# A change to a kernel

A Trainium2 kernel in raw Bass. Each change is traced through the code before it is run; then its result is given, and at the end why.

## The inputs

From the reference program:

~~~python
D_MODEL = 1024
BATCH = 1
SEQ = 256
DEPTH = 2
N_HEADS = 8
HEAD_DIM = 64
ATTN_WIDTH = 512
ROPE_DIM = 16
ROPE_THETA = 500000.0
IDX_HEADS = 8
IDX_DIM = 32
IDX_ROPE_DIM = 8
TOPK_MAX = 256
Q_BLOCK = 128
POOL_GROUPS = 4
POOL_GROUP_DIM = 128
POOL_WIDTH = 512
POOL_WINDOWS = (2, 4, 8, 16)
D_FF = 2816
N_EXPERTS = 8
TOP_K_EXPERTS = 2
D_FF_EXPERT = 3584
N_DENSE = (DEPTH + 1) // 2
N_MOE = DEPTH // 2
EPS = 1e-6
IN_SPLIT_SIZES = (ATTN_WIDTH, ATTN_WIDTH, ATTN_WIDTH, IDX_HEADS * IDX_DIM, IDX_DIM, IDX_HEADS, POOL_WIDTH, D_MODEL, D_MODEL)
IN_WIDTH = 4392
kernel_name = 'hybrid_dsa_pool_moe_block'
_drawn_inputs = setup_inputs
def setup_inputs(seed: int = 0) -> dict:
    key = jax.random.key(seed)
    ks = jax.random.split(key, 20)
    def nrm(k, shape, scale):
        return jax.random.normal(k, shape, jnp.float32) * scale
    return {
        'x': nrm(ks[0], (BATCH, SEQ, D_MODEL), 1.0),
        'mix_norm': 1.0 + nrm(ks[1], (DEPTH, D_MODEL), 0.02),
        'w_in': nrm(ks[2], (DEPTH, D_MODEL, IN_WIDTH), D_MODEL ** -0.5),
        'q_norm': 1.0 + nrm(ks[3], (DEPTH, HEAD_DIM), 0.02),
        'k_norm': 1.0 + nrm(ks[4], (DEPTH, HEAD_DIM), 0.02),
        'w_pool': nrm(ks[5], (DEPTH, POOL_GROUPS, POOL_GROUP_DIM, POOL_GROUP_DIM), POOL_GROUP_DIM ** -0.5),
        'pool_scale': 1.0 + nrm(ks[6], (DEPTH, POOL_WIDTH), 0.1),
        'w_attn_proj': nrm(ks[7], (DEPTH, ATTN_WIDTH, D_MODEL), ATTN_WIDTH ** -0.5),
        'w_pool_proj': nrm(ks[8], (DEPTH, POOL_WIDTH, D_MODEL), POOL_WIDTH ** -0.5),
        'w_out': nrm(ks[9], (DEPTH, D_MODEL, D_MODEL), D_MODEL ** -0.5),
        'ffn_norm': 1.0 + nrm(ks[10], (DEPTH, D_MODEL), 0.02),
        'dense_w1': nrm(ks[11], (N_DENSE, D_MODEL, D_FF), D_MODEL ** -0.5),
        'dense_w3': nrm(ks[12], (N_DENSE, D_MODEL, D_FF), D_MODEL ** -0.5),
        'dense_w2': nrm(ks[13], (N_DENSE, D_FF, D_MODEL), D_FF ** -0.5),
        'moe_router': nrm(ks[14], (N_MOE, D_MODEL, N_EXPERTS), D_MODEL ** -0.5),
        'moe_w1': nrm(ks[15], (N_MOE, N_EXPERTS, D_MODEL, D_FF_EXPERT), D_MODEL ** -0.5),
        'moe_w3': nrm(ks[16], (N_MOE, N_EXPERTS, D_MODEL, D_FF_EXPERT), D_MODEL ** -0.5),
        'moe_w2': nrm(ks[17], (N_MOE, N_EXPERTS, D_FF_EXPERT, D_MODEL), D_FF_EXPERT ** -0.5),
    }
def setup_inputs(seed=0):
    import zlib
    import numpy as np
    out = dict(_drawn_inputs(seed))
    spreads = {}
    factors = {'q_norm': 4.132, 'k_norm': 2.883}
    for name, (base, spread) in spreads.items():
        noise = np.random.default_rng([zlib.crc32(name.encode()), seed]).standard_normal(out[name].shape)
        drawn = base * np.exp(spread * noise) if base else spread * noise
        out[name] = __import__('jax').numpy.asarray(drawn.astype(out[name].dtype))
    for name, factor in factors.items():
        out[name] = (out[name] * factor).astype(out[name].dtype)
    return out
~~~

## The kernel

This version passes the check below. Parts that the changes do not touch are left out, as marked.

~~~python
from contextlib import ExitStack
import numpy as np
import concourse.bass as bass
from concourse import mybir
F32 = mybir.dt.float32
FR = mybir.dt.float32r
I32 = mybir.dt.int32
U32 = mybir.dt.uint32
ALU = mybir.AluOpType
ACT = mybir.ActivationFunctionType
AX = mybir.AxisListType
P = 128
D = 1024
S = 256
TT = S // P
KC = D // P
# ... lines 17 to 24 left out
E = 8
FFE = 3584
# ... lines 27 to 31 left out
SLOTS = 4
LOOK = SLOTS
LEAD = 2
FULL = 2048
HALF = 1024
NB_D = FF // 256
NB_E = FFE // 512
KC_D = FF // P
KC_E = FFE // P
# ... lines 41 to 43 left out
MIX_CHUNKS = 2 + 2 * len(ZCOL) + 4 + 4
DENSE0 = MIX_CHUNKS
LAYER1 = DENSE0 + 2 * NB_D + KC_D
MOE0 = LAYER1 + MIX_CHUNKS
JOB_CHUNKS = 4 * NB_E + KC_E
NJ = 12
C_ID, C_TRI, C_NEG, C_IOTA, C_ONE = 0, 128, 256, 384, 512
C_COS, C_SIN, C_COSI, C_SINI = 640, 656, 672, 680
C_END = 688
# ... lines 53 to 59 left out
def build(nc, A, out):
    with ExitStack() as ctx:
        def sb(name, shape, dt=F32, where=ctx):
            return where.enter_context(nc.sbuf_tensor(name, shape, dt))
        def sem(name):
            return ctx.enter_context(nc.semaphore(name))
        cst = sb("shape_constants", [P, C_END])
# ... lines 67 to 77 left out
        X = sb("x_residual", [P, TT, D])
        hThi = sb("hT_hi", [P, KC, S], FR)
        hTlo = sb("hT_lo", [P, KC, S], FR)
        ident = cst[:, C_ID:C_ID + P]
# ... lines 82 to 122 left out
        moe = ExitStack()
        raw7 = sb("w_raw_7", [P, FULL], F32, moe)
        raw456 = sb("w_raw_456", [P, 3, FULL], F32, moe)
        raw8 = [raw[:, k] for k in range(4)] + [raw456[:, k] for k in range(3)] + [raw7[:]]
        xrhi = sb("x_rows_hi", [P, TT, D], FR, moe)
        xrlo = sb("x_rows_lo", [P, TT, D], FR, moe)
        hehi, helo = hThi[:, :, 0:P], hTlo[:, :, 0:P]
        hidMhi = sb("hiddenM_hi", [P, KC_E, P], FR, moe)
        hidMlo = sb("hiddenM_lo", [P, KC_E, P], FR, moe)
# ... lines 132 to 138 stand in the diff
        rowc = sb("row_picked", [P, 2, TT, E], F32, moe)
        rowf = sb("row_of_choice_f", [P, 2 * TT], F32, moe)
        rowu = sb("row_of_choice", [P, 2 * TT], U32, moe)
        picke = sb("overflow_experts", [P, NJ - E, E], F32, moe)
        lg = sb("router_logits", [P, TT, E], F32, moe)
        v8 = sb("router_top", [P, TT, 8], F32, moe)
        ix8 = sb("router_index", [P, TT, 8], U32, moe)
        ixf = sb("router_index_f", [P, TT, 8], F32, moe)
        m0 = sb("mask_first", [P, TT, E], F32, moe)
        m1 = sb("mask_second", [P, TT, E], F32, moe)
        pr = sb("gate_probs", [P, 4, TT], F32, moe)
        pm = sb("slot_of_token", [P, TT, E], F32, moe)
        ov = sb("overflow", [P, 4, E], F32, moe)
        tmp8 = sb("routing_tmp", [P, TT, E], F32, moe)
        tabf = sb("job_table_f", [P, 16], F32, moe)
        tabi = sb("job_table", [P, 16], I32, moe)
        moe.close()
        late = ExitStack()
        sb("late_raws", [P, 4, FULL], F32, late)
        xg = sb("x_slot_rows", [P, D], F32, late)
        ysb = sb("y_slot_rows", [P, D], F32, late)
# ... lines 160 to 166 stand in the diff
        bank = [ctx.enter_context(nc.psum_tensor(f"bank{i}", [P, 512], F32)) for i in range(8)]
        s_x = sem("x_loaded")
        s_cst = sem("constants_loaded")
        s_par = sem("params_loaded")
# ... lines 171 to 173 left out
        s_ld = [sem(f"chunk_loaded{i}") for i in range(2 * SLOTS)]
        s_hi = sem("chunk_hi")
        s_lo = sem("chunk_lo")
        s_use = sem("chunk_used")
# ... lines 178 to 235 left out
        s_sel = sem("select_ready")
        s_g = sem("gather_done")
        s_ghi = sem("gather_hi")
        s_glo = sem("gather_lo")
        s_xz = sem("slots_filled")
# ... lines 241 to 244 left out
        s_ys = sem("y_slots_stored")
        s_yg = [sem(f"y_rows_gathered_{j}") for j in range(2 * TT)]
        m_si = sem("moe_silu_done")
        m_hm = sem("moe_hidden_done")
        m_ft = sem("moe_hiddenT_done")
# ... lines 250 to 256 stand in the diff
        s_out = sem("out_stored")
        block = ctx.enter_context(nc.Block())
        @block.sync
        def _(sp):
            def load(c, parts, dyn=0):
                if not (isinstance(dyn, int) and c < SLOTS):
                    sp.wait_ge(s_lo, dyn * SLOTS + (c - SLOTS + 1))
                for dst, src in parts:
                    sp.dma_start(dst, src).then_inc(s_ld[c % SLOTS], 16)
            def k_halves(c, w, rows, col, width):
                t = raw[:, c % SLOTS, 0:4 * width].rearrange("p (k n) -> p k n", n=width)
                v = w[rows:rows + 512, col:col + width].rearrange("(k p) n -> p k n", p=P)
                return [(t[:, 0:2], v[:, 0:2]), (t[:, 2:4], v[:, 2:4])]
            def up_pair(c, w1, w3, half, col):
                t = raw[:, c % SLOTS, :].rearrange("p (k n) -> p k n", n=512)
# ... lines 272 to 274 left out
            def down_row(c, w2, row):
                t = raw[:, c % SLOTS, 0:HALF]
                return [(t[:, 512 * j:512 * j + 512], w2[row, 512 * j:512 * j + 512]) for j in range(2)]
            def mixer_loads(l, c):
                w = A["w_in"][l]
# ... lines 280 to 286 stand in the diff
                        if l == 0:
# ... lines 288 to 293 stand in the diff
                        load(c, k_halves(c, A[name][l], 0, 512 * nh, 512))
                        c += 1
                for h in range(2):
                    for nh in range(2):
                        load(c, k_halves(c, A["w_out"][l], 512 * h, 512 * nh, 512))
                        c += 1
            sp.dma_start(cst[:], A["consts"]).then_inc(s_cst, 16)
            sp.dma_start(X[:], A["x"][0].rearrange("(t p) d -> p t d", p=P)).then_inc(s_x, 16)
# ... lines 302 to 313 left out
            def up_chunk(m, e, g):
# ... lines 315 to 317 left out
                for j in range(2):
                    sp.dma_start(t[:, 2 * j:2 * j + 2], v[:, 2 * j:2 * j + 2]).then_inc(s_ld[m % 8], 16)
            def down_chunk(m, e, g):
                sp.dma_start(raw8[m % 8][:, 0:HALF], w2[bass.ds(e * FFE + g * 512 + (m % 4) * P, P), :]
                             ).then_inc(s_ld[m % 8], 32)
            def group(load_chunk, i, e, first, g, more=0):
                for k in range(4):
                    sp.wait_ge(s_lo, i * JOB_CHUNKS + more + (MOE0 + first + k - 8 + 1))
                    load_chunk(first + k, e, g)
            def job_loads(i, e):
# ... lines 328 to 331 left out
                sp.wait_ge(s_xsc, 2 * TT * 16)
                sp.wait_ge(s_g, i * 2 + 2)
                sp.dma_start(xg[:], xslot[bass.ds(i * P + P, P), :]).then_inc(s_xg, 16)
# ... lines 335 to 338 left out
            def store_y(i):
                sp.wait_ge(m_y, i * 2 + (LEAD + 2))
                sp.dma_start(yslot[bass.ds(i * P, P), :], ysb[:]).then_inc(s_ys, 16)
# ... lines 342 to 345 left out
            for m in range(8):
                if m < 4:
                    sp.wait_ge(s_lo, MOE0 + m - SLOTS + 1)
                elif m == 4:
                    sp.wait_ge(s_xd, 6)
                elif m == 7:
                    sp.wait_ge(s_ms, 4)
                up_chunk(m, 0, m // 4)
            with sp.Fori(0, E - 1) as i:
                job_loads(i, i)
                next_job(i, i + 1)
            sp.wait_ge(s_tab, 1)
            njobs = sp.value_load(tabi[0:1, 15:16], min_val=E, max_val=NJ - 1)
            with sp.Fori(E - 1, njobs) as i:
                e = sp.value_load(tabi[0:1, bass.ds(i, 1)], min_val=0, max_val=E - 1)
                job_loads(i, e)
# ... lines 362 to 378 stand in the diff
                if l:
                    pool.wait_ge(s_xd, 4)
                pool.dma_start(band[:], A["pool_band"]).then_inc(s_pool[0], 16)
# ... lines 382 to 388 stand in the diff
                    if c == 0:
# ... lines 390 to 400 stand in the diff
            steps = [0]
            def chain(ins):
                steps[0] += 1
                ins.then_inc(s_act, 1)
                act.wait_ge(s_act, steps[0])
            def split(c, n, dyn=0):
                act.wait_ge(s_ld[c % SLOTS], dyn * 32 + 32 * (c // SLOTS + 1))
                if not (isinstance(dyn, int) and c < SLOTS):
                    act.wait_ge(s_use, dyn * SLOTS + (c - SLOTS + 1))
                act.activation(whi[:, c % SLOTS, 0:n], raw[:, c % SLOTS, 0:n], ACT.Copy).then_inc(s_hi, 1)
            def split_m(m, n, dyn):
                act.wait_ge(s_ld[m % 8], dyn * 32 + 32 * (m // 8 + 1 + (MOE0 // SLOTS if m % 8 < 4 else 0)))
                act.wait_ge(s_use, dyn * 8 + (MOE0 + m - SLOTS + 1))
                act.activation(whi[:, m % SLOTS, 0:n], raw8[m % 8][:, 0:n], ACT.Copy).then_inc(s_hi, 1)
            def ahead(c):
                split(c + LOOK, chunk_words(c + LOOK) if c + LOOK < MOE0 else FULL)
            def hT_hi(te, scale0, js=range(4)):
                for j in js:
                    act.wait_ge(s_tr, 4 * te + j + 1)
                    if scale0 is None:
                        act.activation(hThi[:, 2 * j:2 * j + 2, :], bank[j][:].rearrange("p (k t) -> p k t", t=S),
                                       ACT.Copy).then_inc(s_thi, 1)
# ... lines 423 to 428 left out
            def norm(k):
                if k:
                    act.wait_ge(s_xd, 2 * k)
                for t in range(TT):
                    act.activation(xs[:, t, :], X[:, t, :], ACT.Square, accum_out=st[:, 0, t:t + 1]).then_inc(s_sq, 1)
                act.wait_ge(s_ms, k + 1)
                act.activation(st[:, 2, :], st[:, 1, :], ACT.Sqrt).then_inc(s_rms, 1)
            def layer(l, c0):
                def evac(n):
                    act.wait_ge(s_use, c0 + 2 * n + 2)
# ... lines 439 to 472 left out
                act.activation(qiT[:].rearrange("p c t -> p (c t)"), bank[0][:], ACT.Copy).then_inc(s_idxs, 1)
                act.activation(kiT[:], bank[1][:, 0:S], ACT.Copy).then_inc(s_idxs, 1)
# ... lines 475 to 488 left out
                for j in range(4):
                    act.wait_ge(s_qkT, 4 * l + j + 1)
                    dst = (qT if j < 2 else kT)[:, 2 * (j % 2):2 * (j % 2) + 2, :]
                    act.activation(dst, bank[j][:].rearrange("p (k t) -> p k t", t=S), ACT.Copy).then_inc(s_qks, 1)
# ... lines 493 to 507 left out
                for j in range(2):
                    act.wait_ge(s_df, 2 * l + j + 1)
                    act.activation(diffT[:, 2 * j:2 * j + 2, :], bank[j][:].rearrange("p (k t) -> p k t", t=S),
                                   ACT.Copy).then_inc(s_dfs, 1)
# ... lines 512 to 524 left out
                act.activation(PT0[:, 0:4, :], bank[0][:].rearrange("p (h s) -> p h s", s=P), ACT.Copy).then_inc(s_pta, 1)
                ahead(c + 16)
                for j in range(2):
                    act.wait_ge(s_pt, 6 * l + 2 * j + 3)
                    act.activation(PT[:, j, 0:4, :], bank[2 - 2 * j][:].rearrange("p (h s) -> p h s", s=P),
                                   ACT.Copy).then_inc(s_pta, 1)
                ahead(c + 17)
                for j in range(2):
                    act.wait_ge(s_aT, 2 * l + j + 1)
                    act.activation(aThi[:, 2 * j:2 * j + 2, :], bank[2 + j][:].rearrange("p (k t) -> p k t", t=S),
                                   ACT.Copy).then_inc(s_ahi, 1)
# ... lines 536 to 551 left out
            for name, r, n in (("mix_norm", 0, 16), ("ffn_norm", 16, 16), ("pool_scale", 32, 8)):
                act.dma_start(prow[r:r + n, :], A[name].rearrange("l (k p) -> (l k) p", p=P)).then_inc(s_par, 16)
            for j, name in enumerate(("q_norm", "k_norm")):
                v = nrow[:].rearrange("o (l j d) -> o l j d", l=2, j=2)
                for l in range(2):
                    act.dma_start(v[:, l, j], A[name][l:l + 1, :]).then_inc(s_gn, 16)
# ... lines 558 to 565 left out
            act.activation(wrhi[:], wr[:], ACT.Copy).then_inc(s_wrh, 1)
            layer(0, 0)
            def silu_d(b, q):
                act.wait_ge(s_use, b * 2 + (DENSE0 + 2))
# ... lines 570 to 573 left out
            def hid_hi_d(b, q):
                act.wait_ge(s_ft, b + 1)
                act.activation(hidDhi[:, bass.ds(b * 2, 2), :] if not isinstance(b, int) else hidDhi[:, 2 * b:2 * b + 2, :],
                               bank[q][:].rearrange("p (k t) -> p k t", t=S), ACT.Copy).then_inc(s_fhi, 1)
# ... lines 578 to 609 left out
            for t in range(TT):
                act.activation(xrhi[:, t, :], X[:, t, :], ACT.Copy, scale=st[:, 3, t:t + 1]).then_inc(s_xr, 1)
            ahead(LAYER1 + MIX_CHUNKS - 1)
            def gathered_hi(i):
                for j in range(2):
                    act.wait_ge(s_g, i * 2 + (j + 1))
                    for q in range(4):
                        k = 4 * j + q
                        ins = act.activation(hehi[:, k, :], bank[2 + j][:, q * P:q * P + P], ACT.Copy,
                                             scale=pcol[:, 24 + k:25 + k])
                    ins.then_inc(s_ghi, 1)
            gathered_hi(0)
            for t in range(TT):
                act.activation(xn[:, t, :], X[:, t, :], ACT.Copy, scale=st[:, 3, t:t + 1]).then_inc(s_xn, 1)
            act.nop().then_inc(m_y, LEAD)
            act.nop().then_inc(s_ys, 16)
# ... lines 626 to 634 stand in the diff
                    if not first:
                        act.wait_ge(m_ft, i * NB_E + b)
                    act.activation(hsM[:], bank[4][:], ACT.Silu).then_inc(m_si, 1)
                def hid_hi_m(b, q):
                    act.wait_ge(m_ft, i * NB_E + b + 1)
                    dst = hidMhi[:, 4 * b:4 * b + 4, :] if isinstance(b, int) else hidMhi[:, bass.ds(b * 4, 4), :]
                    act.activation(dst, bank[q][:].rearrange("p (k t) -> p k t", t=P), ACT.Copy).then_inc(m_fhi, 1)
                def up_block(p, n, more=0, dyn=0, first=False):
                    m = 4 * p + LOOK
                    b = more + p
                    split_m(m, n, j8 + dyn)
                    split_m(m + 1, n, j8 + dyn)
# ... lines 647 to 651 left out
                    split_m(m + 2, n, j8 + dyn)
                    split_m(m + 3, n, j8 + dyn)
                up_block(0, FULL, first=True)
                with act.Fori(0, 2) as it:
                    up_block(1, FULL, it * 2, it)
                    up_block(2, FULL, it * 2, it)
                up_block(5, FULL)
                up_block(6, HALF)
# ... lines 660 to 679 stand in the diff
                pe.matmul(dst, ahi, bhi, start=start, stop=False)
                pe.matmul(dst, ahi, blo, start=False, stop=False)
                return pe.matmul(dst, alo, bhi, start=False, stop=stop)
            def weights(c, n, width):
                s = c % SLOTS
                return [t[:, s, 0:n * width].rearrange("p (k n) -> p k n", n=width) for t in (whi, wlo)]
            def chunk(c, dst, ahi, alo, k0, width, start, stop, dyn=0, tiles=TT, n=4, between=None):
                pe.wait_ge(s_lo, dyn * SLOTS + c + 1)
                bhi, blo = weights(c, n, width)
                for t in range(tiles):
                    if t == 1 and between is not None:
# ... lines 691 to 694 left out
                ins.then_inc(s_use, 1)
# ... lines 696 to 853 left out
            pe.transpose(bank[6][:, 0:40], prow[:], cst[0:40, C_ID:C_ID + 40]).then_inc(s_prt, 1)
# ... lines 855 to 858 left out
            pe.matmul(bank[7][:, 0:4 * HD], cst[0:1, C_ONE:C_ONE + P], nrow[:], start=True, stop=True).then_inc(s_prt, 1)
# ... lines 860 to 883 left out
            def down_d(k, halves):
                c = DENSE0 + 2 * NB_D + k
                if 0 in halves:
                    pe.wait_ge(s_flo, k // 2 + 1 + LEAD)
                    pe.wait_ge(s_lo, c + 1)
# ... lines 889 to 895 left out
                if 1 in halves:
                    ins.then_inc(s_use, 1)
# ... lines 898 to 933 left out
            def gather(i):
                if isinstance(i, int):
                    pe.wait_ge(s_sel, 1)
                    for t in range(TT):
                        pe.wait_ge(s_xrl, t + 1)
                        for j in range(2):
                            for q in range(4):
                                k = 4 * j + q
                                for x in (xrhi, xrlo):
                                    ins = pe.matmul(bank[2 + j][:, q * P:q * P + P], x[:, t, k * P:k * P + P],
                                                    selR[:, t, :], start=(t == 0 and q == 0 and x is xrhi),
                                                    stop=(t == TT - 1 and x is xrlo), skip_group_check=True)
                            if t == TT - 1:
                                ins.then_inc(s_g, 1)
                    return
                pe.wait_ge(s_xg, i * 16)
                for j in range(2):
                    for q in range(4):
                        k = 4 * j + q
                        ins = pe.transpose(bank[2 + j][:, q * P:q * P + P], xg[:, k * P:k * P + P], ident)
                    ins.then_inc(s_g, 1)
# ... lines 955 to 962 stand in the diff
                    for f in range(4):
                        ins = pe.transpose(bank[q][:, f * P:f * P + P], hsM[:, f * P:f * P + P], ident)
                    ins.then_inc(m_ft, 1)
                def up_block(b, dyn, q, first=False):
                    for j in range(2):
                        if not first:
                            pe.wait_ge((m_si, m_hm)[j], i * NB_E + b)
                        for h in range(2):
                            chunk(MOE0 + 2 * j + h, [bank[4 + j][:]], hehi, helo, 4 * h, 512, h == 0, h == 1, dyn, tiles=1)
# ... lines 972 to 974 left out
                pe.wait_ge(s_glo, i * 2 + 2)
                up_block(0, i * jd, 0, first=True)
                up_block(1, i * jd + 1, 1)
                with pe.Fori(1, 3) as it:
# ... lines 979 to 985 stand in the diff
                        hiddenT_m(NB_E - 1, (NB_E - 1) % 2)
                    if k == 0:
                        pe.wait_ge(m_flo, i * NB_E + NB_E - 1 + LEAD)
                        pe.wait_ge(m_y, i * 2 + LEAD)
                    if k == KC_E - 4:
                        pe.wait_ge(m_flo, i * NB_E + NB_E + LEAD)
                    pe.wait_ge(s_lo, i * JOB_CHUNKS + c + 1)
# ... lines 993 to 999 stand in the diff
            def chain(ins):
                steps[0] += 1
                ins.then_inc(s_dve, 1)
                dve.wait_ge(s_dve, steps[0])
            def split(c, n, dyn=0):
                dve.wait_ge(s_hi, dyn * SLOTS + c + 1)
                s = c % SLOTS
                dve.tensor_tensor(wlo[:, s, 0:n], raw[:, s, 0:n], whi[:, s, 0:n], ALU.subtract).then_inc(s_lo, 1)
            def split_m(m, n, dyn):
                dve.wait_ge(s_hi, dyn * 8 + (MOE0 + m + 1))
                dve.tensor_tensor(wlo[:, m % SLOTS, 0:n], raw8[m % 8][:, 0:n], whi[:, m % SLOTS, 0:n],
                                  ALU.subtract).then_inc(s_lo, 1)
            def ahead(c):
                split(c + LOOK, chunk_words(c + LOOK) if c + LOOK < MOE0 else FULL)
            def hT_lo(te, scale0, js=range(4)):
                for j in js:
                    dve.wait_ge(s_thi, 4 * te + j + 1)
                    if scale0 is None:
                        dve.tensor_tensor(hTlo[:, 2 * j:2 * j + 2, :], bank[j][:].rearrange("p (k t) -> p k t", t=S),
                                          hThi[:, 2 * j:2 * j + 2, :], ALU.subtract).then_inc(s_tlo, 1)
# ... lines 1020 to 1050 left out
            def layer(l, c0):
# ... lines 1052 to 1091 left out
                def row_max(t):
                    chain(dve.tensor_reduce(sx[:, t, 0, :], L[:] if t else L0, AX.X, ALU.max))
                    dve.tensor_scalar(sx[:, t, 1, :], sx[:, t, 0, :], -1.0, None, ALU.mult).then_inc(s_mx, 1)
                def gate_pool(nh):
                    dve.wait_ge(s_use, c0 + 2 * NZ + nh + 1)
                    for t in range(TT):
                        v = zb[:, ZGP + nh, t]
                        ins = dve.tensor_tensor(v, v, bank[6 + t][:], ALU.mult)
                    ins.then_inc(s_gp, 1)
                def merge(nh):
                    dve.wait_ge(s_use, c0 + 2 * NZ + 3 + nh)
                    ga, gp = zb[:, ZGA + nh], zb[:, ZGP + nh]
                    for t in range(TT):
                        ins = dve.tensor_tensor(ga[:, t], ga[:, t], bank[4 + 2 * nh + t][:], ALU.mult)
                    chain(ins)
                    dve.tensor_tensor(ga, ga, gp, ALU.add).then_inc(s_m, 1)
# ... lines 1108 to 1114 stand in the diff
                    ins.then_inc(s_xd, 1)
                ahead(c)
                ahead(c + 1)
                dve.wait_ge(s_za, 2 * NZ * l + 2)
# ... lines 1119 to 1121 left out
                dve.tensor_scalar(wis[:], zi[:, :, 9 * IDIM:IDXW], IH ** -0.5, None, ALU.mult).then_inc(s_idx, 1)
# ... lines 1123 to 1177 left out
                for t in range(TT):
# ... lines 1179 to 1181 left out
                    dve.tensor_tensor(ao[:, t, :].rearrange("p (a q d) -> p a q d", a=4, q=2),
                                      bank[4 + t][:].rearrange("p (a q d) -> p a q d", a=4, q=2),
                                      sx[:, t, 3, :].rearrange("p (q a o) -> p a q o", q=2, o=1).broadcast_to([P, 4, 2, HD]),
                                      ALU.mult).then_inc(s_ao, 1)
                ahead(c + 17)
                for j in range(2):
                    dve.wait_ge(s_ahi, 2 * l + j + 1)
                    dve.tensor_tensor(aTlo[:, 2 * j:2 * j + 2, :], bank[2 + j][:].rearrange("p (k t) -> p k t", t=S),
                                      aThi[:, 2 * j:2 * j + 2, :], ALU.subtract).then_inc(s_alo, 1)
# ... lines 1191 to 1226 left out
            dve.tensor_tensor(wrlo[:], wr[:], wrhi[:], ALU.subtract).then_inc(s_wrh, 1)
# ... lines 1228 to 1234 left out
            def hid_lo_d(b, q):
# ... lines 1236 to 1238 left out
                dve.tensor_tensor(lo, bank[q][:].rearrange("p (k t) -> p k t", t=S), hi, ALU.subtract).then_inc(s_flo, 1)
# ... lines 1240 to 1270 left out
            dve.wait_ge(s_use, LAYER1)
# ... lines 1272 to 1299 left out
            def rows_lo(t):
                dve.wait_ge(s_xr, t + 1)
                dve.scalar_tensor_tensor(xrlo[:, t, :], X[:, t, :], st[:, 3, t:t + 1], xrhi[:, t, :],
                                         ALU.mult, ALU.subtract).then_inc(s_xrl, 1)
# ... lines 1304 to 1306 left out
            chain(dve.scalar_tensor_tensor(pm[:], pos, 1.0, tmp8[:], ALU.add, ALU.mult))
            chain(dve.tensor_scalar(pm[:], pm[:], -1.0, None, ALU.add))
            for t in range(TT):
                ins = dve.tensor_scalar(selR[:, t, :], cst[:, C_IOTA:C_IOTA + P], pm[:, t, 0:1], None, ALU.is_equal)
            ins.then_inc(s_sel, 1)
            rows_lo(1)
            dve.tensor_tensor(pr[:, 0, :], v8[:, :, 1], v8[:, :, 0], ALU.subtract).then_inc(s_gd, 1)
            over, cum, rank, one8 = (ov[:, i, :] for i in range(4))
            nq = NJ - E
            dve.wait_ge(s_pos, 2)
            dve.tensor_scalar(over, bank[7][:, 0:E], float(P), None, ALU.is_gt)
            chain(dve.memset(one8, 1.0))
# ... lines 1319 to 1325 stand in the diff
            iotas = cst[:, C_IOTA:C_IOTA + E].rearrange("p (o e) -> p o e", o=1)
            dve.tensor_tensor(picke[:], pick[:], iotas.broadcast_to([P, nq, E]), ALU.mult)
            dve.tensor_scalar(past[:], pm[:], float(P), None, ALU.is_ge)
            dve.scalar_tensor_tensor(rowe[:], iotas.broadcast_to([P, TT, E]), float(P), pm[:], ALU.mult, ALU.add)
            chain(dve.scalar_tensor_tensor(one8, iota8, -1.0, rank, ALU.mult, ALU.add))
            dve.tensor_reduce(tabf[:, E:NJ], picke[:], AX.X, ALU.add)
            chain(dve.tensor_scalar(one8, one8, float(E - 2), float(P), ALU.add, ALU.mult))
            chain(dve.tensor_tensor(past[:], past[:], ov[:, 3:4, :].broadcast_to([P, TT, E]), ALU.mult))
            dve.tensor_copy(tabi[:], tabf[:]).then_inc(s_tab, 1)
            chain(dve.tensor_tensor(rowe[:], rowe[:], past[:], ALU.add))
            for c, m in enumerate((m0, m1)):
                ins = dve.tensor_tensor(rowc[:, c], m[:], rowe[:], ALU.mult)
            chain(ins)
            chain(dve.tensor_reduce(rowf[:], rowc[:].rearrange("p c t e -> p (c t) e"), AX.X, ALU.add))
            dve.tensor_copy(rowu[:], rowf[:]).then_inc(s_row, 1)
            def gates():
                dve.wait_ge(s_ge, 1)
                chain(dve.tensor_scalar(pr[:, 2, :], pr[:, 1, :], 1.0, None, ALU.add))
                chain(dve.reciprocal(pr[:, 2, :], pr[:, 2, :]))
                chain(dve.tensor_tensor(pr[:, 3, :], pr[:, 1, :], pr[:, 2, :], ALU.mult))
            def gathered_lo(i):
                for j in range(2):
                    dve.wait_ge(s_ghi, i * 2 + (j + 1))
                    for q in range(4):
                        k = 4 * j + q
                        ins = dve.scalar_tensor_tensor(helo[:, k, :], bank[2 + j][:, q * P:q * P + P],
                                                       pcol[:, 24 + k:25 + k], hehi[:, k, :], ALU.mult, ALU.subtract)
                    ins.then_inc(s_glo, 1)
            gathered_lo(0)
# ... lines 1355 to 1362 stand in the diff
                    dve.wait_ge(s_use, i * JOB_CHUNKS + b * 4 + (MOE0 + 4))
                    dve.tensor_tensor(hsM[:], hsM[:], bank[5][:], ALU.mult).then_inc(m_hm, 1)
                def hid_lo_m(b, q):
                    dve.wait_ge(m_fhi, i * NB_E + b + 1)
                    dve.tensor_tensor(hidMlo[:, 4 * b:4 * b + 4, :], bank[q][:].rearrange("p (k t) -> p k t", t=P),
                                      hidMhi[:, 4 * b:4 * b + 4, :], ALU.subtract).then_inc(m_flo, 1)
                def up_block(b, n):
                    m = 4 * b + LOOK
                    split_m(m, n, j8)
                    split_m(m + 1, n, j8)
                    if b:
                        hid_lo_m(b - 1, (b - 1) % 2)
                    split_m(m + 2, n, j8)
                    mul_m(b)
# ... lines 1377 to 1402 stand in the diff
    i = np.arange(P)
    c[:, C_ID:C_ID + P] = np.eye(P)
    c[:, C_TRI:C_TRI + P] = i[:, None] < i[None, :]
    c[:, C_NEG:C_NEG + P] = np.where(i[None, :] <= i[:, None], 0.0, NEG)
    c[:, C_IOTA:C_IOTA + P] = i[None, :]
# ... lines 1408 to 1424 left out
def kernel(**inputs):
# ... lines 1426 to 1430 left out
    A = {n[3:]: nc.dram_tensor(n, a.shape, mybir.dt.from_np(a.dtype), kind="ExternalInput").ap()
# ... lines 1432 to 1436 left out
~~~

## The check

Each version is built for the chip and then run in the instruction-level simulator with its race detector on. The run must end, and the outputs must be finite and agree with the reference within bounds. A version can fail by a data race, a semaphore race, a deadlock, NaN or inf, wrong values, a read of memory that it has not written, or a refusal by the build. The simulator fills memory that was never written with NaN and refuses most reads of bytes that still belong to an earlier tile.

## Change 1, to the kernel above

~~~diff
--- before.py
+++ after.py
@@ -132,7 +132,18 @@
         hsM = sb("hiddenM", [P, 512], F32, moe)
         lgT = hsM[0:E, 0:S]
         selR = sb("select", [P, TT, P], FR, moe)
+        selT = sb("selectT", [P, S], FR, moe)
+        identR = sb("identity_r", [P, P], FR, moe)
+        yhi, ylo = hThi[:, :, P:S], hTlo[:, :, P:S]
         silu0 = sb("silu_first", [P, 1], F32, moe)
+        lbase = sb("first_row_of_last_job", [P, 1], F32, moe)
+        lrel = sb("row_in_last_job", [P, 2, TT], F32, moe)
+        lin = sb("choice_in_last_job", [P, 2, TT], F32, moe)
+        lpos = sb("slot_in_last_job", [P, TT], F32, moe)
+        lrow = sb("row_in_earlier_job", [P, 2, TT], F32, moe)
+        lgate = sb("gate_in_last_job", [P, TT], F32, moe)
+        egate = sb("gate_in_earlier_job", [P, 2, TT], F32, moe)
+        rowg = sb("row_to_gather", [P, 2 * TT], U32, moe)
         pick = sb("overflow_pick", [P, NJ - E, E], F32, moe)
         past = sb("past_first_job", [P, TT, E], F32, moe)
         rowe = sb("row_by_expert", [P, TT, E], F32, moe)
@@ -160,7 +171,7 @@
         y0 = sb("y_first_choice", [P, TT, D], F32, late)
         sb("late_hidden", [P, D], F32, late)
         xn = sb("x_scaled_rows", [P, TT, D], F32, late)
-        yg = [[y[:, t, :] for t in range(TT)] for y in (y0, xn)]
+        yg = [[y0[:, t, :] for t in range(TT)], [xg[:], ysb[:]]]
         late.close()
         xslot = nc.dram_tensor("x_by_slot", (NJ * P, D), F32).ap()
         yslot = nc.dram_tensor("y_by_slot", (NJ * P, D), F32).ap()
@@ -250,7 +261,15 @@
         m_fhi = sem("moe_hiddenT_hi")
         m_flo = sem("moe_hiddenT_lo")
         m_y = sem("moe_y_in_sbuf")
-        s_go = sem("all_y_rows_stored")
+        s_go = sem("earlier_y_rows_stored")
+        s_idr = sem("identity_ready")
+        s_rg = sem("rows_to_gather_ready")
+        s_st = sem("last_selectT_done")
+        s_sts = sem("last_selectT_in_sbuf")
+        s_yl = sem("last_y_half_done")
+        s_yhi = sem("last_y_hi")
+        s_ylo = sem("last_y_lo")
+        s_sca = sem("last_y_scattered")
         m_xa = sem("moe_x_added")
         s_dve = sem("dve_step")
         s_act = sem("act_step")
@@ -280,7 +299,7 @@
                 for h in range(2):
                     load(c, k_halves(c, w, 512 * h, 1536, IDXW))
                     c += 1
-                fill = [xslot[P * j:P * j + P, :] for j in range(NJ)] + [yslot[P * j:P * j + P, :] for j in range(E, NJ)]
+                fill = [xslot[P * j:P * j + P, :] for j in range(NJ)] + [yslot[P * j:P * j + P, :] for j in range(E - 1, NJ)]
                 for q, col in enumerate(ZCOL):
                     for h in range(2):
                         load(c, k_halves(c, w, 512 * h, col, 512))
@@ -288,6 +307,8 @@
                             if c == 2:
                                 sp.wait_ge(s_x, 16)
                             sp.dma_start(fill[2 * q + h], X[:, h, :]).then_inc(s_xz, 16)
+                            if 2 * q + h == 15:
+                                sp.dma_start(fill[16], X[:, 0, :]).then_inc(s_xz, 16)
                         c += 1
                 for name in ("w_pool_proj", "w_attn_proj"):
                     for nh in range(2):
@@ -362,17 +383,14 @@
                 with sp.If(i < njobs - 1):
                     en = sp.value_load(tabi[0:1, bass.ds(i + 1, 1)], min_val=0, max_val=E - 1)
                     next_job(i, en)
-            for k in range(SLOTS):
-                sp.wait_ge(s_lo, njobs * JOB_CHUNKS + (MOE0 + k - 8 + 1))
-                for j in range(2):
-                    sp.dma_start(raw8[k][:, 128 * j:128 * j + 128], A["moe_w2"][0, 0, 0:P, 0:P]).then_inc(s_ld[k], 16)
-            store_y(njobs - 1)
-            sp.wait_ge(s_ys, njobs * 16 + 16)
+            sp.wait_ge(s_ys, njobs * 16)
             sp.nop().then_inc(s_go, 1)
-            for t in range(TT):
-                sp.wait_ge(m_xa, 2 * t + 2)
-                sp.dma_start(out[0, t * P:t * P + P, :], X[:, t, :]).then_inc(s_out, 16)
-            sp.wait_ge(s_out, 16 * TT)
+            for nh in range(2):
+                for t in range(TT):
+                    sp.wait_ge(m_xa, 2 * TT + TT * nh + t + 1)
+                    sp.dma_start(out[0, t * P:t * P + P, 512 * nh:512 * nh + 512], X[:, t, 512 * nh:512 * nh + 512]
+                                 ).then_inc(s_out, 16)
+            sp.wait_ge(s_out, 16 * 2 * TT)
         @block.gpsimd
         def _(pool):
             for l in range(2):
@@ -382,7 +400,7 @@
                 pool.dma_start(wpool[:], A["w_pool"][l].rearrange("g c d -> c g d")).then_inc(s_pool[1], 16)
                 if l == 0:
                     pool.dma_start(wr[:], A["moe_router"][0].rearrange("(k p) e -> p k e", p=P)).then_inc(s_wrl, 16)
-            pool.wait_ge(s_xz, (2 * NJ - E) * 16)
+            pool.wait_ge(s_xz, (2 * NJ - E + 1) * 16)
             pool.wait_ge(s_row, 1)
             for c in range(2):
                 for t in range(TT):
@@ -390,11 +408,12 @@
                         pool.wait_ge(s_xn, t + 1)
                     pool.indirect_dma_start(xslot, bass.IndirectOffsetOnAxis(rowu[:, c * TT + t:c * TT + t + 1], 0),
                                             xn[:, t, :], None).then_inc(s_xsc, 16)
+            pool.wait_ge(s_rg, 1)
             pool.wait_ge(s_go, 1)
-            for t in range(TT):
-                for c in range(2):
+            for c in range(2):
+                for t in range(TT):
                     pool.indirect_dma_start(yg[c][t], None, yslot,
-                                            bass.IndirectOffsetOnAxis(rowu[:, c * TT + t:c * TT + t + 1], 0)
+                                            bass.IndirectOffsetOnAxis(rowg[:, c * TT + t:c * TT + t + 1], 0)
                                             ).then_inc(s_yg[c * TT + t], 16)
         @block.scalar
         def _(act):
@@ -626,9 +645,10 @@
             act.wait_ge(s_gd, 1)
             act.activation(pr[:, 1, :], pr[:, 0, :], ACT.Exp).then_inc(s_ge, 1)
             act.wait_ge(s_tab, 1)
-            njobs = act.value_load(tabi[0:1, 15:16], min_val=E, max_val=NJ - 1)
+            final = act.value_load(tabi[0:1, 14:15], min_val=E - 1, max_val=NJ - 2)
             act.activation(silu0[:], cst[:, C_ONE:C_ONE + 1], ACT.Silu)
-            with act.Fori(0, njobs) as i:
+            act.activation(identR[:], ident, ACT.Copy).then_inc(s_idr, 1)
+            def job(i, last=False):
                 j8 = i * (JOB_CHUNKS // 8)
                 def silu_m(b, first):
                     act.wait_ge(s_use, i * JOB_CHUNKS + b * 4 + (MOE0 + 2))
@@ -660,20 +680,32 @@
                 d0 = 4 * NB_E + LOOK
                 for k in range(4):
                     split_m(d0 + k, HALF, j8)
-                gathered_hi(i + 1)
+                if last:
+                    act.wait_ge(s_st, 1)
+                    act.activation(selT[:], bank[2][:, 0:S], ACT.Copy).then_inc(s_sts, 1)
+                else:
+                    gathered_hi(i + 1)
                 hid_hi_m(NB_E - 1, (NB_E - 1) % 2)
                 with act.Fori(0, 2) as it:
                     for k in range(4, 12):
                         split_m(d0 + k, HALF, j8 + it)
                 for k in range(20, 24):
                     split_m(d0 + k, HALF, j8)
-                for k in range(24, 27):
+                if last:
+                    for nh in range(2):
+                        act.wait_ge(s_yl, nh + 1)
+                        act.activation(yhi[:, 4 * nh:4 * nh + 4, :], bank[6 + nh][:].rearrange("p (k n) -> p k n", n=P),
+                                       ACT.Copy).then_inc(s_yhi, 1)
+                    return
+                for k in range(24, 28):
                     split_m(d0 + k, FULL, j8)
-                split_m(d0 + 27, FULL, j8)
                 act.wait_ge(s_use, i * JOB_CHUNKS + (MOE0 + JOB_CHUNKS))
                 act.wait_ge(s_ys, i * 16 + 16)
                 for j in range(2):
                     act.activation(ysb[:, 512 * j:512 * j + 512], bank[6 + j][:], ACT.Copy).then_inc(m_y, 1)
+            with act.Fori(0, final) as i:
+                job(i)
+            job(final, last=True)
         @block.tensor
         def _(pe):
             def three(dst, ahi, alo, bhi, blo, start, stop):
@@ -955,8 +987,8 @@
             gather(0)
             keep_busy(6, 0)
             pe.wait_ge(s_tab, 1)
-            njobs = pe.value_load(tabi[0:1, 15:16], min_val=E, max_val=NJ - 1)
-            with pe.Fori(0, njobs) as i:
+            final = pe.value_load(tabi[0:1, 14:15], min_val=E - 1, max_val=NJ - 2)
+            def job(i, last=False):
                 jd = JOB_CHUNKS // SLOTS
                 def hiddenT_m(b, q):
                     pe.wait_ge(m_hm, i * NB_E + b + 1)
@@ -979,7 +1011,14 @@
                     for u in range(2):
                         up_block(it * 2 + u, i * jd + (it * 2 + u), u)
                 up_block(NB_E - 1, i * jd + (NB_E - 1), 0)
-                gather(i + 1)
+                if last:
+                    pe.wait_ge(s_sel, 2)
+                    pe.wait_ge(s_idr, 1)
+                    for t in range(TT):
+                        ins = pe.matmul(bank[2][:, t * P:t * P + P], selR[:, t, :], identR[:], start=True, stop=True)
+                    ins.then_inc(s_st, 1)
+                else:
+                    gather(i + 1)
                 for k in range(KC_E):
                     c = MOE0 + 4 * NB_E + k
                     if k == 4:
@@ -993,7 +1032,21 @@
                     for nh in range(2):
                         w = [x[:, c % SLOTS, 512 * nh:512 * nh + 512] for x in (whi, wlo)]
                         ins = three(bank[6 + nh][:], hidMhi[:, k, :], hidMlo[:, k, :], *w, k == 0, k == KC_E - 1)
-                    ins.then_inc(s_use, 1)
+                        if last and k == KC_E - 1:
+                            ins.then_inc(s_yl, 1)
+                    if not (last and k == KC_E - 1):
+                        ins.then_inc(s_use, 1)
+            with pe.Fori(0, final) as i:
+                job(i)
+            job(final, last=True)
+            pe.wait_ge(s_sts, 1)
+            for nh in range(2):
+                pe.wait_ge(s_ylo, nh + 1)
+                for t in range(TT):
+                    for y in (yhi, ylo):
+                        ins = pe.matmul(bank[2 + 2 * nh + t][:], selT[:, t * P:t * P + P], y[:, 4 * nh:4 * nh + 4, :],
+                                        start=(y is yhi), stop=(y is ylo))
+                    ins.then_inc(s_sca, 1)
         @block.vector
         def _(dve):
             steps = [0]
@@ -1108,7 +1161,7 @@
                 def add_out(nh):
                     dve.wait_ge(s_use, c0 + MIX_CHUNKS - 1 + nh)
                     if l == 0 and nh == 0:
-                        dve.wait_ge(s_xz, (2 * NJ - E) * 16)
+                        dve.wait_ge(s_xz, (2 * NJ - E + 1) * 16)
                     for t in range(TT):
                         v = X[:, t, 512 * nh:512 * nh + 512]
                         ins = dve.tensor_tensor(v, v, bank[4 + 2 * nh + t][:], ALU.add)
@@ -1319,7 +1372,8 @@
             chain(dve.tensor_tensor_scan(cum, one8, over, 0.0, ALU.mult, ALU.add))
             chain(dve.tensor_tensor(rank, cum, over, ALU.mult))
             dve.tensor_copy(tabf[:, 0:E], iota8)
-            dve.memset(tabf[:, NJ:15], 0.0)
+            dve.memset(tabf[:, NJ:14], 0.0)
+            dve.tensor_scalar(tabf[:, 14:15], cum[:, E - 1:E], float(E - 1), None, ALU.add)
             dve.tensor_scalar(tabf[:, 15:16], cum[:, E - 1:E], float(E), None, ALU.add)
             number = cst[:, C_IOTA + 1:C_IOTA + 1 + nq].rearrange("p (q o) -> p q o", o=1).broadcast_to([P, nq, E])
             chain(dve.tensor_tensor(pick[:], ov[:, 2:3, :].broadcast_to([P, nq, E]), number, ALU.is_equal))
@@ -1355,8 +1409,28 @@
             split(LAYER1 + MIX_CHUNKS - 1 + LOOK, FULL)
             gates()
             dve.wait_ge(s_tab, 1)
-            njobs = dve.value_load(tabi[0:1, 15:16], min_val=E, max_val=NJ - 1)
-            with dve.Fori(0, njobs) as i:
+            final = dve.value_load(tabi[0:1, 14:15], min_val=E - 1, max_val=NJ - 2)
+            def last_rows():
+                row = rowf[:].rearrange("p (c t) -> p c t", t=TT)
+                chain(dve.tensor_scalar(lbase[:], tabf[:, 14:15], float(P), None, ALU.mult))
+                chain(dve.tensor_scalar(lrel[:], row, lbase[:], None, ALU.subtract))
+                dve.tensor_tensor(lpos[:], lrel[:, 0, :], lrel[:, 1, :], ALU.max)
+                chain(dve.tensor_scalar(lin[:], lrel[:], 0.0, None, ALU.is_ge))
+                for t in range(TT):
+                    ins = dve.tensor_scalar(selR[:, t, :], cst[:, C_IOTA:C_IOTA + P], lpos[:, t:t + 1], None, ALU.is_equal)
+                ins.then_inc(s_sel, 1)
+            def last_gates():
+                row = rowf[:].rearrange("p (c t) -> p c t", t=TT)
+                for c in range(2):
+                    ins = dve.tensor_tensor(lrow[:, c, :], row[:, 1 - c, :], row[:, c, :], ALU.subtract)
+                dve.tensor_tensor(egate[:], pr[:, 2:4, :], lin[:], ALU.mult)
+                chain(ins)
+                chain(dve.tensor_tensor(lrow[:], lrow[:], lin[:], ALU.mult))
+                chain(dve.tensor_tensor(lrow[:], lrow[:], row, ALU.add))
+                dve.tensor_copy(rowg[:], lrow[:].rearrange("p c t -> p (c t)")).then_inc(s_rg, 1)
+                chain(dve.tensor_tensor(lgate[:], egate[:, 0, :], egate[:, 1, :], ALU.add))
+                chain(dve.tensor_tensor(egate[:], pr[:, 2:4, :], egate[:], ALU.subtract))
+            def job(i, last=False):
                 j8 = i * (JOB_CHUNKS // 8)
                 def mul_m(b):
                     dve.wait_ge(m_si, i * NB_E + b + 1)
@@ -1377,26 +1451,45 @@
                     split_m(m + 3, n, j8)
                 for b in range(NB_E - 1):
                     up_block(b, FULL)
+                    if last and b == 2:
+                        last_rows()
+                    if last and b == 3:
+                        last_gates()
                 up_block(NB_E - 1, HALF)
                 d0 = 4 * NB_E + LOOK
                 for k in range(4):
                     split_m(d0 + k, HALF, j8)
-                gathered_lo(i + 1)
+                if not last:
+                    gathered_lo(i + 1)
                 hid_lo_m(NB_E - 1, (NB_E - 1) % 2)
                 with dve.Fori(0, 2) as it:
                     for k in range(4, 12):
                         split_m(d0 + k, HALF, j8 + it)
                 for k in range(20, 24):
                     split_m(d0 + k, HALF, j8)
-                for k in range(24, 27):
-                    split_m(d0 + k, FULL, j8)
-                split_m(d0 + 27, FULL, j8)
-            for t in range(TT):
-                for c in range(2):
+                if not last:
+                    for k in range(24, 28):
+                        split_m(d0 + k, FULL, j8)
+            with dve.Fori(0, final) as i:
+                job(i)
+            job(final, last=True)
+            for c in range(2):
+                for t in range(TT):
                     dve.wait_ge(s_yg[c * TT + t], 16)
                     if c:
-                        dve.wait_ge(m_xa, 2 * t + 1)
-                    dve.scalar_tensor_tensor(X[:, t, :], yg[c][t], pr[:, 2 + c, t:t + 1], X[:, t, :],
+                        dve.wait_ge(m_xa, t + 1)
+                    dve.scalar_tensor_tensor(X[:, t, :], yg[c][t], egate[:, c, t:t + 1], X[:, t, :],
+                                             ALU.mult, ALU.add).then_inc(m_xa, 1)
+            for nh in range(2):
+                dve.wait_ge(s_yhi, nh + 1)
+                dve.tensor_tensor(ylo[:, 4 * nh:4 * nh + 4, :], bank[6 + nh][:].rearrange("p (k n) -> p k n", n=P),
+                                  yhi[:, 4 * nh:4 * nh + 4, :], ALU.subtract).then_inc(s_ylo, 1)
+            for nh in range(2):
+                for t in range(TT):
+                    dve.wait_ge(s_sca, 2 * nh + t + 1)
+                    dve.wait_ge(m_xa, TT + t + 1)
+                    v = X[:, t, 512 * nh:512 * nh + 512]
+                    dve.scalar_tensor_tensor(v, bank[2 + 2 * nh + t][:], lgate[:, t:t + 1], v,
                                              ALU.mult, ALU.add).then_inc(m_xa, 1)
 def shape_constants():
     c = np.zeros((P, C_END), np.float32)
~~~

### Trace

1. The hunks, in order.
 - Allocations: `selT`, `identR`, small `l*` tiles, `egate` and `rowg` join the `moe` stack. `yhi`/`ylo` are columns P:S of `hThi`/`hTlo`.
 - `yg[1]` moves from `xn` to `[xg[:], ysb[:]]`.
 - Nine semaphores join, from `s_idr` to `s_sca`.
 - SP: `fill` gains one yslot block (E-1). The dummy loads and `store_y(njobs - 1)` go. `s_go` follows `s_ys >= njobs*16`. The output is stored in halves.
 - Pool: `s_xz` counts rise by 16, `s_rg` is waited, and gathers run c-major from `rowg`.
 - ACT, PE, DVE: the loop body becomes `job(i)` for `final` trips, then `job(final, last=True)`. The last y is scattered by matmul into banks 2 to 5.
 - DVE: `tabf[:, 14:15]` holds final; `last_rows`, `last_gates` and the new combine are added.

2. Fill count. NJ=12 and E=8 give 12 + 5 = 17 fills. The loop's `2 * q + h` runs 0..15, since the old count was 2*12-8=16. At 15 the extra `fill[16]` is issued. The waits are (2*NJ-E+1)*16 = 17*16. The counts agree.

3. Is final right? `cum` at E-1 counts the overflow experts, and adding E-1 = 7 gives the index of the last job; njobs = 8 + the same count. `tabf[:, 14:15]` is written before the chained `pick`, well before `tabi` is copied with `s_tab`. The range 7..10 matches `NJ - 2`.

4. Chunk accounting in the last job. JOB_CHUNKS = 4*7+28 = 56 and d0 = 28+4 = 32. Splits k=0..23 end at m = 55, the job's last chunk; k=24..27 belonged to a next job and are skipped by both ACT and DVE. SP's dummy loads fed exactly those four. PE skips only the last `s_use`, while ACT at m=55 needs use up to chunk 51. No engine is left short.

5. Is `s_go` reachable without the last store? ACT's nop gives 16, and `act.wait_ge(s_ys, i * 16 + 16)` in job i needs i earlier stores, so jobs 0..final-1 store one each: 16 + 16*final = njobs*16. The definition of `next_job` is left out, but the old final wait of njobs*16+16 with one more `store_y` fits. It is met. It also covers the read of `ysb`, so the gather into `ysb` follows the last DMA out of it.

6. `selR` is rewritten by `last_rows` after b=2. The old readers are PE's `gather(0)`; DVE ran `gathered_lo(0)` after `s_ghi`, itself after `s_g`. PE then waits `s_sel >= 2` and `s_idr`. `selT` goes bank 2 → ACT, after `s_st`; PE waits `s_sts` before overwriting bank 2. Bank 2's earlier reading by DVE was closed by `s_glo`. Nothing open here.

7. Banks at the tail. `s_yl` 1 rides on the last matmul into bank 6 and 2 on bank 7. ACT reads 6 while PE writes 7, which are different banks. DVE reads bank 6 only after `s_yhi` 1. Scatter matmuls use banks 2..5; banks 4 and 5 were read by silu and `mul_m`, closed by `m_hm` in the last `hiddenT_m`. The Trainium skill's PSUM page calls a shared bank and quadrant at the same time a collision; no pair here overlaps.

8. Row arithmetic. A token has at most one choice in the last job, since that job holds one expert. `lin` marks it; `lrow` replaces it by the other choice's row, and `egate` is zero there. `lpos` is the larger of the relative rows, negative if neither belongs. The matmul selR.T times identity gives slot × token, so `selT` as stationary gives tokens as output rows. `chain(ins)` in `last_gates` waits for the second `lrow` write, and `egate` is followed by two further chains before it is read. Values hold.

9. `m_xa`: first choices give 1, 2; second choices wait t+1 and give 3, 4; scatter adds wait 3, 4 and give 5..8. SP waits 2*TT + TT*nh + t + 1 = 5, 6, 7, 8. Closed.

10. The new destination `xg`: who else writes it? In the untouched `job_loads(i, e)` stand `sp.wait_ge(s_g, i * 2 + 2)` and `sp.dma_start(xg[:], xslot[bass.ds(i * P + P, P), :]).then_inc(s_xg, 16)`. They stand at the body's own indentation, so they also run for the last i. For final = 7: job_loads(0) loads job 1's rows, and so on; job_loads(6) loads job 7's; job_loads(7) loads rows 1024..1151, for a job 8 that does not exist.

11. Who waits for that last load? The printed waiter is PE's `gather`: `pe.wait_ge(s_xg, i * 16)`. Formerly `gather(i + 1)` ran in every job, the last with s_xg >= 8*16. Now it sits under `else`, so the largest wait is gather(7), s_xg >= 7*16. The eighth load reaches 8*16 with no printed wait on it.

12. Does another chain order it before the Pool gather into `yg[1][0] = xg[:]`? Pool waits `s_rg` (DVE, at b=3) and `s_go`. SP issues the `s_go` nop after the `xg` load in program order, but its wait before that is on `s_ys`, raised by stores out of `ysb`. The later chunk loads wait on `s_lo`, which follows other DMAs' `s_ld`. The Trainium skill's DMA page says DMAs of one issuing engine do not complete in FIFO order and that only the completion semaphore at its full count orders them. Here the writers are even on two queues, SP's and Pool's.

13. Could left-out lines close it? Four lines in `job_loads` before the load and four after are not printed. After `job_loads` in the last trip the printed code goes straight through a false `If` to `s_ys` and `s_go`. The `s_go` hunk adds no `s_xg` wait. The printed lines give no order.

14. Consequence. The load of rows (final+1)*P.. into `xg` and the indirect gather `yg[1][0]` write the same 4 KiB per partition with nothing between them; DVE's later read of `xg` waits only on `s_yg[2]`. In time the load would usually land early, so values might come out right, but the ordering is missing on every schedule.

15. The other new gather targets. `y0` lies on `xrlo` in the overlay (32 KiB raws, then 8 KiB `xrhi` under `xg` and `ysb`, then 8 KiB `xrlo`); PE's reads of it ended in `gather(0)`. PE's own transposes of `xg` in gather(final) ended with `s_g`, before the final-1 y evacuation that `s_ys` covers. Only the surplus load is unordered.

16. Space grows by a little over 2 KiB in the `moe` stack; the total cannot be formed from the printed lines.

17. Weighing: counts, banks and arithmetic close. One fault stands: the surplus `xg` load in the last job lost its only printed waiter when `gather(i + 1)` was skipped, while `xg` became a gather destination. The forecast is a data race on `xg` between an SP DMA and a Pool DMA; wrong values are possible only as a rarer consequence.

Verdict before the run: it fails with a data race (chance of passing: 17 in 100).

### Result

The version passed the check. It also gave the right result on a Trainium2 chip.

## Why change 1 passed

A near version was refused by the build:

~~~text
negative_wait: it waits on a semaphore against a negative constant, or a register that may be negative, for which a chip waits for ever: leave such a wait out: ['Activation_tmp_2290', 'Activation_tmp_2355', 'Activation_tmp_2361', 'Activation_tmp_2383', 'Activation_tmp_2404', 'Activation_tmp_2408', 'Activation_tmp_2445', 'Activation_tmp_2461', 'Activation_tmp
~~~

From that version to this one (the hunks that bear on the fault; 5 others are left out):

~~~diff
--- before.py
+++ after.py
@@ -645,5 +646,5 @@
             act.activation(pr[:, 1, :], pr[:, 0, :], ACT.Exp).then_inc(s_ge, 1)
             act.wait_ge(s_tab, 1)
-            njobs = act.value_load(tabi[0:1, 15:16], min_val=E, max_val=NJ - 1)
+            final = act.value_load(tabi[0:1, 14:15], min_val=E - 1, max_val=NJ - 2)
             act.activation(silu0[:], cst[:, C_ONE:C_ONE + 1], ACT.Silu)
             act.activation(identR[:], ident, ACT.Copy).then_inc(s_idr, 1)
@@ -703,7 +704,7 @@
                 for j in range(2):
                     act.activation(ysb[:, 512 * j:512 * j + 512], bank[6 + j][:], ACT.Copy).then_inc(m_y, 1)
-            with act.Fori(0, njobs - 1) as i:
+            with act.Fori(0, final) as i:
                 job(i)
-            job(njobs - 1, last=True)
+            job(final, last=True)
         @block.tensor
         def _(pe):
@@ -987,5 +988,5 @@
             keep_busy(6, 0)
             pe.wait_ge(s_tab, 1)
-            njobs = pe.value_load(tabi[0:1, 15:16], min_val=E, max_val=NJ - 1)
+            final = pe.value_load(tabi[0:1, 14:15], min_val=E - 1, max_val=NJ - 2)
             def job(i, last=False):
                 jd = JOB_CHUNKS // SLOTS
@@ -1036,7 +1037,7 @@
                     if not (last and k == KC_E - 1):
                         ins.then_inc(s_use, 1)
-            with pe.Fori(0, njobs - 1) as i:
+            with pe.Fori(0, final) as i:
                 job(i)
-            job(njobs - 1, last=True)
+            job(final, last=True)
             pe.wait_ge(s_sts, 1)
             for nh in range(2):
@@ -1372,5 +1373,6 @@
             chain(dve.tensor_tensor(rank, cum, over, ALU.mult))
             dve.tensor_copy(tabf[:, 0:E], iota8)
-            dve.memset(tabf[:, NJ:15], 0.0)
+            dve.memset(tabf[:, NJ:14], 0.0)
+            dve.tensor_scalar(tabf[:, 14:15], cum[:, E - 1:E], float(E - 1), None, ALU.add)
             dve.tensor_scalar(tabf[:, 15:16], cum[:, E - 1:E], float(E), None, ALU.add)
             number = cst[:, C_IOTA + 1:C_IOTA + 1 + nq].rearrange("p (q o) -> p q o", o=1).broadcast_to([P, nq, E])
@@ -1408,8 +1410,8 @@
             gates()
             dve.wait_ge(s_tab, 1)
-            njobs = dve.value_load(tabi[0:1, 15:16], min_val=E, max_val=NJ - 1)
+            final = dve.value_load(tabi[0:1, 14:15], min_val=E - 1, max_val=NJ - 2)
             def last_rows():
                 row = rowf[:].rearrange("p (c t) -> p c t", t=TT)
-                chain(dve.tensor_scalar(lbase[:], tabf[:, 15:16], -1.0, float(P), ALU.add, ALU.mult))
+                chain(dve.tensor_scalar(lbase[:], tabf[:, 14:15], float(P), None, ALU.mult))
                 chain(dve.tensor_scalar(lrel[:], row, lbase[:], None, ALU.subtract))
                 dve.tensor_tensor(lpos[:], lrel[:, 0, :], lrel[:, 1, :], ALU.max)
@@ -1469,7 +1471,7 @@
                     for k in range(24, 28):
                         split_m(d0 + k, FULL, j8)
-            with dve.Fori(0, njobs - 1) as i:
+            with dve.Fori(0, final) as i:
                 job(i)
-            job(njobs - 1, last=True)
+            job(final, last=True)
             for c in range(2):
                 for t in range(TT):
~~~

The near version formed the last job as `njobs - 1` and called `job(njobs - 1, last=True)`. With that `i`, ACT's `act.wait_ge(m_ft, i * NB_E + b)` becomes `njobs*7 - 7 + b`, and the wait in `hid_hi_m` becomes `njobs*7 - 6 + b`. In the first wait, which `first` skips for block 0, the constant beside the register is negative for every block; in the second it is negative for every block but the last. The true value is positive, since njobs is at least 8, but the message refuses "a negative constant, or a register that may be negative". The part of the message shown lists Activation instructions without their source lines, so which printed wait each name stands for is not shown. The rule comes from the message.

This version puts the subtraction in data: `dve.tensor_scalar(tabf[:, 14:15], cum[:, E - 1:E], float(E - 1), None, ALU.add)`, copied to `tabi` before `s_tab`. ACT, PE and DVE then read `final` with `min_val=E - 1`, so every printed wait in `job(final, last=True)` has a nonnegative constant.

The suspected `xg` overlap stopped neither the check of this version nor its run on the chip; the near version was refused at the build. Likely, later SP transfers order it: the DMA page makes each engine's semaphore write land after all its earlier writes, across queues, so a later 16-engine transfer's full count also covers the `xg` load. The printed lines do not fix that transfer's place.

The trace in hindsight. Steps 12 and 14 went wrong. The surplus load is real: the former `gather(i + 1)` needed `s_xg` at njobs*16, so the load does run in the last job, and its direct waiter is gone. But step 12 took `s_xg` to be the only possible order, dismissing "The later chunk loads wait on `s_lo`, which follows other DMAs' `s_ld`". The DMA page denies FIFO completion for a later transfer on fewer engines. It also calls the increment strongly ordered behind all earlier writes of its engine. A later 128-partition chunk, waited through `s_ld`, `s_hi` and `s_lo`, can therefore prove the `xg` load landed. Step 14's "missing on every schedule" and step 17's finding did not follow.

Step 3 checked the value and range of `final` but never asked why it has its own column. Substituting `njobs - 1` into `act.wait_ge(m_ft, i * NB_E + b)` would have shown the constant -7 + b, negative for every b up to 6.

Two counts were also wrong, without bearing on the verdict. Step 1 counts nine new semaphores, but the diff adds eight, from `s_idr` to `s_sca`. Step 16 gives a little over 2 KiB, but `selT` takes 1 KiB per partition, `identR` 512 bytes and the eight small tiles 100 bytes, a little over 1.5 KiB.

To carry over. When a loop's last trip is peeled and its index comes from a register, expand each semaphore wait and check that its constant is not negative. Before calling two DMAs unordered, check whether a later transfer on the first one's queue and on the same engines has been waited to its full count.
